# A change to a kernel

A Trainium2 kernel in Tile for eight cores. Each change is traced through the code before it is run; then its result is given, and at the end why.

## The inputs

From the reference program:

~~~python
D_MODEL = 1024
BATCH = 1
SEQ = 128
DEPTH = 2
DEC_BATCH = 1
DEC_SEQ = 512
PAST_LEN = 128
GRID_W = 64
POS_BASE = 10000.0
EPS = 1e-6
N_MOD = 9
D_FF = 2816
N_HEADS_A = 16
HEAD_DIM_A = 64
D_INNER_A = N_HEADS_A * HEAD_DIM_A
N_GROUPS_A = 2
D_STATE = 128
CONV_A = 5
SSD_CHUNK = 128
D_XBC = D_INNER_A + 2 * N_GROUPS_A * D_STATE
POOL_WINDOWS = (2, 4, 8, 16)
N_POOL_GROUPS = len(POOL_WINDOWS)
POOL_GROUP_DIM = 128
D_POOL = N_POOL_GROUPS * POOL_GROUP_DIM
D_IN_EVEN = D_INNER_A + D_XBC + 2 * N_HEADS_A + D_POOL
D_OUT_EVEN = D_INNER_A + D_POOL
N_HEADS_C = 8
MLP_CHUNK = 128
D_C = 1024
HEAD_DIM_C = D_C // N_HEADS_C
D_D = 1024
CONV_D = 31
D_IN_ODD = 2 * D_C + 2 * D_D
D_OUT_ODD = D_C + D_D
N_EVEN = (DEPTH + 1) // 2
N_ODD = DEPTH // 2
kernel_name = 'hybrid_ssd_pool_gmlp_conformer_diffusion_step'
_first_inputs = setup_float32
_narrow_inputs = setup_float32
~~~

The reference program's inputs, by name, type and shape, before any split over the cores:

~~~text
x_prompt: bfloat16 [1, 128, 1024]
x_sample: bfloat16 [1, 512, 1024]
c: bfloat16 [1, 1024]
state_ssd: bfloat16 [1, 1, 2, 16, 64, 128]
c_ctx: bfloat16 [1024]
w_mod: bfloat16 [2, 1024, 9216]
b_mod: bfloat16 [2, 9216]
norm_g: bfloat16 [2, 3, 1024]
ffn_w_gate: bfloat16 [2, 2, 1024, 2816]
ffn_w_up: bfloat16 [2, 2, 1024, 2816]
ffn_w_down: bfloat16 [2, 2, 2816, 1024]
ev_w_in: bfloat16 [1, 1024, 3104]
ev_conv_w: bfloat16 [1, 5, 1536]
ev_conv_b: bfloat16 [1, 1536]
ev_dt_bias: bfloat16 [1, 2, 16]
ev_a_log: bfloat16 [1, 2, 16]
ev_d_skip: bfloat16 [1, 16]
ev_ssd_norm_g: bfloat16 [1, 1024]
ev_pool_w: bfloat16 [1, 4, 128, 128]
ev_pool_scale: bfloat16 [1, 512]
ev_w_out: bfloat16 [1, 1536, 1024]
od_w_in: bfloat16 [1, 1024, 4096]
od_v_ln_g: bfloat16 [1, 1024]
od_v_ln_b: bfloat16 [1, 1024]
od_sp_w: bfloat16 [1, 8, 128, 128]
od_sp_b: bfloat16 [1, 8, 128]
od_dw_w: bfloat16 [1, 31, 1024]
od_dw_b: bfloat16 [1, 1024]
od_cn_g: bfloat16 [1, 1024]
od_cn_b: bfloat16 [1, 1024]
od_w_out: bfloat16 [1, 2048, 1024]
final_norm_g: bfloat16 [1024]
~~~

## The kernel

This version passes the check below. Parts that the changes do not touch are left out, as marked.

~~~python
import math
import numpy as np
import concourse.bass as bass
from concourse import mybir
BF = mybir.dt.bfloat16
F32 = mybir.dt.float32
I32 = mybir.dt.int32
ACT = mybir.ActivationFunctionType
OP = mybir.AluOpType
AX = mybir.AxisListType
ALL = ("core_a", "core_b", "hbm")
GROUPS = [list(range(8))]
D, FF, T = 1024, 2816, 640
FL = FF // 8
EPS = 1e-6
CHUNKS = (("A", 0, 384), ("B", 384, 640))
WINDOWS = (2, 4, 8, 16)
def input_shard_spec():
    return {
        "x_prompt": (None, None, ALL),
        "x_sample": (None, None, ALL),
        "c": (None, ALL),
# ... lines 23 to 42 left out
    }
def _segs(c0, c1):
    out = []
    if c0 < 128:
        out.append((0, 128 - c0, 0))
    if c1 > 128:
        out.append((max(c0, 128) - c0, c1 - c0, 1))
    return out
def _pos_table():
    q = D // 4
    freqs = np.exp(-math.log(10000.0) * np.arange(q, dtype=np.float32) / q).astype(np.float32)
    t = np.arange(512)
    ar = (t // 64).astype(np.float32)[:, None] * freqs
    ac = (t % 64).astype(np.float32)[:, None] * freqs
    pos = np.concatenate([np.sin(ar), np.cos(ar), np.sin(ac), np.cos(ac)], axis=-1)
    return np.ascontiguousarray(pos.T.astype(np.float32)).reshape(8, 128, 512)
def _band_table():
    def full(L, w):
        t = np.arange(L)
        lo = np.clip(t - w // 2, 0, L)
        hi = np.clip(t - w // 2 + w, 0, L)
        s = np.arange(L)[:, None]
        m = ((s >= lo) & (s < hi)).astype(np.float32) / (hi - lo).astype(np.float32)
        return m - np.eye(L, dtype=np.float32)
    out = np.zeros((8, 128, 6, 128), np.float32)
    for r in range(8):
# ... lines 69 to 75 left out
        out[r, :, 5] = b[256:384, 128:256]
    return out
def kernel(tc, ins, outs):
    nc = tc.nc
# ... lines 80 to 85 left out
    consts = np.stack([eye, tri, tri.T], axis=1)
    const_bf_d = nc.inline_tensor(np.ascontiguousarray(consts).astype(bf), name="const_bf")
    eye_d = nc.inline_tensor(eye, name="eye_f32")
    with (
        tc.sbuf_pool(name="per", bufs=1) as per,
# ... lines 91 to 93 left out
    ):
        V, S, P, PE = nc.vector, nc.scalar, nc.gpsimd, nc.tensor
        def mm(bufs=5):
            return ps.tile([128, 512], F32, name="mm", tag="mm", bufs=bufs)
        def ac(dt=F32, n=512):
            return ps.tile([128, n], dt, name="ac", tag="ac", bufs=3)
        last_pe = [None]
        def matmul(out, lhsT, rhs, start, stop):
            last_pe[0] = PE.matmul(out, lhsT, rhs, start=start, stop=stop)
        pending = []
        def pump(n=1):
            for _ in range(n):
                if not pending:
                    return
                inst = pending.pop(0)()
                if last_pe[0] is not None:
                    tc.add_manual_dep(
                        inst.ins,
                        last_pe[0].ins.name,
                        mybir.DependencyInfo(mybir.DependencyClass.Sync, mybir.DependencyReason.DATA),
                        reason="paced load",
                    )
        cb = per.tile([128, 3, 128], BF, name="cb")
        ident = cb[:, 0, :]
        identf = per.tile([128, 128], F32, name="identf")
        csb = per.tile([128, 2], BF, name="csb")
        nc.sync.dma_start(out=csb[:, 0:1], in_=ins["c_ctx"][:].unsqueeze(1))
        nc.sync.dma_start(out=csb[:, 1:2], in_=ins["c"][0, :].unsqueeze(1))
        wm = {}
        def load_wm(l, j0, j1):
            t = wk.tile([128, 3 * D], BF, name="wm", tag="wm", bufs=3)
            wm[(l, j0)] = t
            return nc.sync.dma_start(out=t[:], in_=ins["w_mod"][l, :, j0 * D:j1 * D])
        load_wm(0, 0, 3)
        nc.sync.dma_start(out=cb[:], in_=const_bf_d[:, :, :])
        xtok = per.tile([128, 5, 128], BF, name="xtok")
        nc.sync.dma_start(out=xtok[:, 0, :], in_=ins["x_prompt"][0])
        nc.sync.dma_start(out=xtok[:, 1:5, :], in_=ins["x_sample"][0].rearrange("(n p) d -> p n d", p=128))
        rows = per.tile([128, 128], BF, name="rows")
        V.memset(rows[:], 0.0)
        dsl = bass.ds(pid * 128, 128)
        nc.sync.dma_start(out=rows[0:6, :], in_=ins["norm_g"].rearrange("l s d -> (l s) d"))
        nc.sync.dma_start(out=rows[6:7, :], in_=ins["final_norm_g"][:].unsqueeze(0))
        nc.sync.dma_start(
            out=rows[7:25, :],
            in_=ins["b_mod"].rearrange("l (j d) -> (l j) d", d=D)[:, dsl],
        )
        pos = per.tile([128, 512], F32, name="pos")
        nc.sync.dma_start(
            out=pos[:], in_=pos_d[:, :, :].rearrange("r p t -> (r p) t")[bass.ds(pid * 128, 128), :]
        )
        grp = pid // 4
        nc.sync.dma_start(out=rows[25:30, :], in_=ins["ev_conv_w"][0][:, dsl])
        nc.sync.dma_start(out=rows[30:35, :], in_=ins["ev_conv_w"][0][:, bass.ds(grp * 128 + 1024, 128)])
        nc.sync.dma_start(out=rows[35:40, :], in_=ins["ev_conv_w"][0][:, bass.ds(grp * 128 + 1280, 128)])
        nc.sync.dma_start(out=rows[40:41, :], in_=ins["ev_conv_b"][:, dsl])
        nc.sync.dma_start(out=rows[41:42, :], in_=ins["ev_conv_b"][:, bass.ds(grp * 128 + 1024, 128)])
        nc.sync.dma_start(out=rows[42:43, :], in_=ins["ev_conv_b"][:, bass.ds(grp * 128 + 1280, 128)])
        nc.sync.dma_start(out=rows[43:44, :], in_=ins["ev_ssd_norm_g"][:, :])
        half = pid // 2
        nc.sync.dma_start(out=rows[44:45, :], in_=ins["ev_pool_scale"][:, bass.ds(half * 128, 128)])
        nc.sync.dma_start(out=rows[45:76, :], in_=ins["od_dw_w"][0])
        for i, nme in enumerate(("od_dw_b", "od_cn_g", "od_cn_b", "od_v_ln_g", "od_v_ln_b")):
            nc.sync.dma_start(out=rows[76 + i:77 + i, :], in_=ins[nme][:, :])
        nc.sync.dma_start(out=identf[:], in_=eye_d[:, :])
        ones = per.tile([128, 1], BF, name="ones")
        V.memset(ones[:], 1.0)
        wg, wu, wd = {}, {}, {}
        def decl_ffn(l, s):
            k = (l, s)
            wg[k] = per.tile([128, 8, FL], BF, name=f"wg{l}{s}", tag="wg", bufs=2)
            wu[k] = per.tile([128, 8, FL], BF, name=f"wu{l}{s}", tag="wu", bufs=2)
            wd[k] = per.tile([128, 3, D], BF, name=f"wd{l}{s}", tag="wd", bufs=2)
            def half_load(t, src, h):
                return lambda: nc.sync.dma_start(
                    out=t[:, 4 * h:4 * h + 4, :],
                    in_=src.rearrange("(k p) f -> p k f", p=128)[:, 4 * h:4 * h + 4, :],
                )
            res = []
            for h in range(2):
                res.append(half_load(wg[k], ins["ffn_w_gate"][l, s], h))
                res.append(half_load(wu[k], ins["ffn_w_up"][l, s], h))
            src = ins["ffn_w_down"][l, s]
            res.append(lambda: nc.sync.dma_start(
                out=wd[k][:, 0:2, :], in_=src[0:256, :].rearrange("(k p) f -> p k f", p=128)))
            res.append(lambda: nc.sync.dma_start(out=wd[k][0:96, 2, :], in_=src[256:352, :]))
            return res
        loads0 = decl_ffn(0, 0)
        for f in loads0[:4]:
            f()
        load_wm(0, 3, 6)
        for f in loads0[4:]:
            f()
        load_wm(0, 6, 9)
        wev = per.tile([128, 8, 4, 128], BF, name="wev", tag="wmi")
        wpd = per.tile([128, 8, 68], BF, name="wpd")
        wevo = per.tile([128, 2, D], BF, name="wevo", tag="wmo")
        evw = ins["ev_w_in"][0].rearrange("(k p) c -> p k c", p=128)
        ev_off = (pid * 128, pid * 128 + 1024, grp * 128 + 2048, grp * 128 + 2304)
        for q in range(4):
            pending.append(lambda q=q: nc.sync.dma_start(out=wev[:, :, q, :], in_=evw[:, :, bass.ds(ev_off[q], 128)]))
        pending.append(lambda: nc.sync.dma_start(out=wpd[:, :, 0:64], in_=evw[:, :, bass.ds(pid * 64 + 2592, 64)]))
        pending.append(lambda: nc.sync.dma_start(out=wpd[:, :, 64:66], in_=evw[:, :, bass.ds(pid * 2 + 2560, 2)]))
        pending.append(lambda: nc.sync.dma_start(out=wpd[:, :, 66:68], in_=evw[:, :, bass.ds(pid * 2 + 2576, 2)]))
        pending.append(lambda: nc.sync.dma_start(out=wevo[:, 0, :], in_=ins["ev_w_out"][0][bass.ds(pid * 128, 128), :]))
        pending.append(lambda: nc.sync.dma_start(
            out=wevo[:, 1, :], in_=ins["ev_w_out"][0][bass.ds(half * 128 + 1024, 128), :]))
        poolw = per.tile([64, 128], BF, name="poolw")
        pending.append(lambda: nc.sync.dma_start(
            out=poolw[:], in_=ins["ev_pool_w"][0].rearrange("g c d -> (g c) d")[bass.ds(pid * 64, 64), :]))
        band = per.tile([128, 6, 128], BF, name="band")
        pending.append(lambda: nc.sync.dma_start(
            out=band[:], in_=band_d[:, :, :, :].rearrange("r p a b -> (r p) a b")[bass.ds(pid * 128, 128), :, :]))
        dtb = per.tile([128, 4], BF, name="dtb")
        alog = per.tile([128, 4], BF, name="alog")
        pending.append(lambda: nc.sync.dma_start(
            out=dtb[:], in_=ins["ev_dt_bias"].rearrange("o d h -> (o d h)").partition_broadcast(128)))
        pending.append(lambda: nc.sync.dma_start(
            out=alog[:], in_=ins["ev_a_log"].rearrange("o d h -> (o d h)").partition_broadcast(128)))
        dsk = per.tile([128, 1], BF, name="dsk")
        for h in range(2):
            pending.append(lambda h=h: nc.sync.dma_start(
                out=dsk[64 * h:64 * h + 64, :], in_=ins["ev_d_skip"][0, h:h + 1].partition_broadcast(64)))
        h0 = per.tile([128, 2, 128], BF, name="h0")
        pending.append(lambda: nc.sync.dma_start(
            out=h0[:], in_=ins["state_ssd"][0, 0].rearrange("d h p n -> (h p) d n")))
        pending += decl_ffn(0, 1)
        for j in (0, 3, 6):
            pending.append(lambda j=j: load_wm(1, j, j + 3))
        n_before_l1 = len(pending)
        pending += decl_ffn(1, 0)
        wod = per.tile([128, 8, 4, 128], BF, name="wod", tag="wmi")
        wodo = per.tile([128, 2, D], BF, name="wodo", tag="wmo")
        odw = ins["od_w_in"][0].rearrange("(k p) c -> p k c", p=128)
        for q in range(4):
            pending.append(lambda q=q: nc.sync.dma_start(
                out=wod[:, :, q, :], in_=odw[:, :, bass.ds(pid * 128 + q * 1024, 128)]))
        for q in range(2):
            pending.append(lambda q=q: nc.sync.dma_start(
                out=wodo[:, q, :], in_=ins["od_w_out"][0][bass.ds(pid * 128 + q * 1024, 128), :]))
        spw = per.tile([128, 128], BF, name="spw")
        spb = per.tile([1, 128], BF, name="spb")
        vlb = per.tile([1, 128], BF, name="vlb")
        pending.append(lambda: nc.sync.dma_start(out=spw[:], in_=ins["od_sp_w"][0, 0]))
        pending.append(lambda: nc.sync.dma_start(out=spb[:], in_=ins["od_sp_b"][0]))
        pending.append(lambda: nc.sync.dma_start(out=vlb[:], in_=ins["od_v_ln_b"][:, :]))
        pending += decl_ffn(1, 1)
        def allgather(out, in_, pattern, stream):
            with tc.collective(replica_groups=GROUPS, shared_outs=[out], sems=1, stream=stream) as cc:
                n = cc.remote_dma_broadcast_einops(out, in_, remote_sem=cc.sems[0], repeat=pattern)
                cc.wait_inc(cc.sems[0], n, acquire=[out])
        def alltoall(out, in_, stream):
            with tc.collective(replica_groups=GROUPS, shared_outs=[out], sems=1, stream=stream) as cc:
                n = cc.remote_dma_broadcast_einops(
                    out, in_, remote_sem=cc.sems[0], rearrange="R p S f -> S p R f")
                cc.wait_inc(cc.sems[0], n, acquire=[out])
        def rsqrt(v, n, tag):
            y = wk.tile([128, n], F32, name="rs_y", tag="rs_y" + tag)
            t = wk.tile([128, n], F32, name="rs_t", tag="rs_t" + tag)
            V.tensor_scalar(t[:].bitcast(I32), v.bitcast(I32), 1, None, op0=OP.logical_shift_right)
            V.tensor_scalar(y[:].bitcast(I32), t[:].bitcast(I32), -1, 0x5F3759DF, op0=OP.mult, op1=OP.add)
            for _ in range(3):
                V.tensor_tensor(t[:], y[:], y[:], op=OP.mult)
                V.scalar_tensor_tensor(t[:], t[:], -0.5, v, op0=OP.mult, op1=OP.mult)
                V.scalar_tensor_tensor(y[:], t[:], 1.5, y[:], op0=OP.add, op1=OP.mult)
            return y
        def free_bcast(out_ps, col_of, n):
            for k in range(n):
                matmul(out_ps[:, k * 128:(k + 1) * 128], col_of(k).to_broadcast([128, 128]), identf[:], True, True)
        vec = per.tile([128, 128], F32, name="vec")
        pv = ac(BF, 1024)
        PE.transpose(pv[:, 0:128], rows[:], ident)
        V.tensor_copy(vec[:], pv[:, 0:128])
        scb = per.tile([128, 2], BF, name="scb")
        S.activation(scb[:], csb[:], ACT.Silu)
        mods = per.tile([128, 18, 2], F32, name="mods")
        aT = per.tile([128, 6, 2], F32, name="aT")
        gT = per.tile([128, 6, 2], F32, name="gT")
        shT = per.tile([128, 6, 2], BF, name="shT")
        def mod_part(l, js, stream="M"):
            nj = len(js)
            pm = ac()
            for i, j in enumerate(js):
                t = wm[(l, j - j % 3)]
                for s in range(8):
                    o = (s * nj + i) * 2
                    c0 = (j % 3) * D + s * 128
                    matmul(pm[:, o:o + 2], t[:, c0:c0 + 128], scb[:], True, True)
            mp = wk.tile([128, 8, nj * 2], F32, name="mp", tag="mp%d" % nj, bufs=1)
            mr = wk.tile([128, 8, nj * 2], F32, name="mr", tag="mr%d" % nj, bufs=1)
            V.tensor_copy(mp[:].rearrange("p a b -> p (a b)"), pm[:, 0:16 * nj])
            alltoall(mr[:], mp[:], stream)
            q0 = l * 9 + js[0]
            dst = mods[:, q0:q0 + nj, :]
            ms = wk.tile([128, nj * 2], F32, name="ms", tag="ms%d" % nj, bufs=1)
            V.tensor_reduce(ms[:], mr[:].rearrange("p r c -> p c r"), axis=AX.X, op=OP.add)
            V.tensor_tensor(
                dst, ms[:].rearrange("p (j c) -> p j c", c=2),
                vec[:, 7 + q0:7 + q0 + nj].unsqueeze(2).to_broadcast([128, nj, 2]), op=OP.add)
            for j in js:
                q, i = l * 9 + j, l * 3 + j // 3
                if j % 3 == 0:
                    V.tensor_copy(shT[:, i, :], mods[:, q, :])
                elif j % 3 == 1:
                    V.tensor_scalar(aT[:, i, :], mods[:, q, :], 1.0, vec[:, i:i + 1], op0=OP.add, op1=OP.mult)
                else:
                    V.tensor_scalar(gT[:, i, :], mods[:, q, :], 0.5 if j != 5 else 1.0, None, op0=OP.mult)
        mod_part(0, [0, 1, 2])
        xT = per.tile([128, T], F32, name="xT")
        px = ac(BF, 1024)
        for k in range(5):
            PE.transpose(px[:, k * 128:(k + 1) * 128], xtok[:, k, :], ident)
        V.tensor_copy(xT[:, 0:128], px[:, 0:128])
        V.tensor_tensor(xT[:, 128:640], px[:, 128:640], pos[:], op=OP.add)
        gathered = {}
        def send_x(i, ch):
            name, c0, c1 = ch
            W, n = c1 - c0, (c1 - c0) // 128
            sc = 2 if name == "A" else 0
            so = W + sc
            PW = so + 2 * n
            sq = wk.tile([128, W], BF, name="sq", tag="sq" + name, bufs=1)
            S.activation(sq[:], xT[:, c0:c1], ACT.Square)
            payf = xc.tile([128, PW // 2], F32, name="pay", tag="pay" + name)
            pay = payf[:].bitcast(BF)
            for a, b, cnd in _segs(c0, c1):
                V.tensor_scalar(pay[:, a:b], xT[:, c0 + a:c0 + b], aT[:, i, cnd:cnd + 1], None, op0=OP.mult)
            if sc:
                V.tensor_copy(pay[:, W:W + 2], shT[:, i, :])
            pss = ac()
            for k in range(n):
                matmul(pss[:, k:k + 1], sq[:, k * 128:(k + 1) * 128], ones[:], True, True)
            V.tensor_copy(payf[:, so // 2:so // 2 + n], pss[:, 0:n])
            xg = xc.tile([128, 8, PW // 2], F32, name="xg", tag="xg" + name)
            allgather(xg[:], payf[:], "R p f -> S p R f", name)
            gathered[name] = (xg, so)
        def norm_of(ch):
            name, c0, c1 = ch
            W, n = c1 - c0, (c1 - c0) // 128
            xg, so = gathered[name]
            v = wk.tile([128, n], F32, name="nv", tag="nv" + name)
            V.tensor_reduce(
                v[:], xg[:, :, so // 2:so // 2 + n].rearrange("p s c -> p c s"),
                axis=AX.X, op=OP.add)
            V.tensor_scalar(v[:], v[:], 1.0 / D, EPS, op0=OP.mult, op1=OP.add)
            y = rsqrt(v[:], n, name)
            pb = ac()
            free_bcast(pb, lambda k: y[:, k:k + 1], n)
            rb = wk.tile([128, W], F32, name="rb", tag="rb" + name)
            S.copy(rb[:], pb[:, 0:W])
            return xg[:].bitcast(BF), y, rb
        def proj(xg, lhs_of, M, N):
            p = mm()
            for k in range(8):
                matmul(p[0:M, 0:N], lhs_of(k), xg[:, k, 0:N], k == 0, k == 7)
            return p
        def send_y(i, ch, parts):
            name, c0, c1 = ch
            W = c1 - c0
            pt = xc.tile([128, 8, W], BF, name="pt", tag="pt" + name)
            for j in range(8):
                p = mm()
                for q, (lhs_of, rhs) in enumerate(parts):
                    matmul(p[:, 0:W], lhs_of(j), rhs, q == 0, q == len(parts) - 1)
                if j % 2:
                    V.tensor_copy(pt[:, j, :], p[:, 0:W])
                else:
                    S.copy(pt[:, j, :], p[:, 0:W])
                pump()
            rv = xc.tile([128, 8, W], BF, name="rv", tag="rv" + name)
            alltoall(rv[:], pt[:], name)
            p = ac()
            for r in range(8):
                matmul(p[:, 0:W], ident, rv[:, r, :], r == 0, r == 7)
            for a, b, cnd in _segs(c0, c1):
                V.scalar_tensor_tensor(
                    xT[:, c0 + a:c0 + b], p[:, a:b], gT[:, i, cnd:cnd + 1], xT[:, c0 + a:c0 + b],
                    op0=OP.mult, op1=OP.add)
        ffn_bias = {}
        def ffn(l, s, ch):
            name, c0, c1 = ch
            W = c1 - c0
            i = l * 3 + s * 2
            k = (l, s)
            xg, y, rb = norm_of(ch)
            N = W + (2 if name == "A" else 0)
            if name == "A":
                bias = wk.tile([128, 3, 2, 2], F32, name="fb", tag="fb")
                ffn_bias[k] = bias
            bias = ffn_bias[k]
            hs = []
            for f in range(3):
                M = 128 if f < 2 else 96
                pg = proj(xg, lambda kk: wg[k][:, kk, f * 128:f * 128 + M], M, N)
                pu = proj(xg, lambda kk: wu[k][:, kk, f * 128:f * 128 + M], M, N)
                if name == "A":
                    V.tensor_copy(bias[0:M, f, 0, :], pg[0:M, W:W + 2])
                    V.tensor_copy(bias[0:M, f, 1, :], pu[0:M, W:W + 2])
                t1 = wk.tile([128, W], BF, name="t1", tag="t1" + name)
                t2 = wk.tile([128, W], BF, name="t2", tag="t2" + name)
                V.tensor_tensor(t1[0:M, :], pg[0:M, 0:W], rb[0:M, :], op=OP.mult)
                V.tensor_tensor(t2[0:M, :], pu[0:M, 0:W], rb[0:M, :], op=OP.mult)
                sg = wk.tile([128, W], BF, name="sg", tag="sg" + name)
                h = wk.tile([128, W], BF, name="h%d" % f, tag="h%d%s" % (f, name), bufs=1)
                for a, b, cnd in _segs(c0, c1):
                    S.activation(sg[0:M, a:b], t1[0:M, a:b], ACT.Silu, bias=bias[0:M, f, 0, cnd:cnd + 1])
                    V.scalar_tensor_tensor(
                        h[0:M, a:b], t2[0:M, a:b], bias[0:M, f, 1, cnd:cnd + 1], sg[0:M, a:b],
                        op0=OP.add, op1=OP.mult)
                hs.append(h[0:M, :])
                pump(2)
            send_y(i, ch, [
                (lambda j, f=f: wd[k][0:hs[f].shape[0], f, j * 128:(j + 1) * 128], hs[f]) for f in range(3)])
        def even_mixer():
            i = 1
            diag = per.tile([128, 15, 128], BF, name="diag5")
            for q in range(15):
                P.tensor_scalar(diag[:, q, :], ident, vec[:, 25 + q:26 + q], None, op0=OP.mult)
            cin = per.tile([128, 3, 648], BF, name="cin")
            P.memset(cin[:], 0.0)
            zs = per.tile([128, T], BF, name="zs", tag="mx0")
            utok = per.tile([128, 5, 64], BF, name="utok")
            dtr = per.tile([128, 5, 4], F32, name="dtr")
            bias = per.tile([128, 4, 2], F32, name="evb")
            bpd = per.tile([128, 2, 68], F32, name="bpd")
            def cpos(t):
                return t + 2 if t < 128 else t + 6
            for ch in CHUNKS:
                name, c0, c1 = ch
                W = c1 - c0
                xg, y, rb = norm_of(ch)
                N = W + (2 if name == "A" else 0)
                for q in (1, 2, 3, 0):
# ... lines 427 to 429 left out
                    t1 = wk.tile([128, W], BF, name="t1", tag="t1" + name)
                    V.tensor_tensor(t1[:], p[:, 0:W], rb[:], op=OP.mult)
                    for a, b, cnd in _segs(c0, c1):
                        bq = bias[:, q, cnd:cnd + 1]
                        if q == 0:
                            S.activation(zs[:, c0 + a:c0 + b], t1[:, a:b], ACT.Silu, bias=bq)
                        else:
                            o = cpos(c0 + a)
                            S.activation(cin[:, q - 1, o:o + b - a], t1[:, a:b], ACT.Identity, bias=bq)
                if name == "A":
                    for cnd in range(2):
                        p = ac()
                        for k in range(8):
                            matmul(p[:, 0:68], xg[:, k, W + cnd:W + cnd + 1].to_broadcast([128, 128]),
# ... lines 444 to 446 left out
                for k2 in range(W // 128):
                    tt = c0 // 128 + k2
                    cnd = 0 if tt == 0 else 1
                    p = ac()
                    for k in range(8):
                        matmul(p[:, 0:68], xg[:, k, k2 * 128:(k2 + 1) * 128], wpd[:, k, :], k == 0, k == 7)
                    V.scalar_tensor_tensor(
                        utok[:, tt, :], p[:, 0:64], y[:, k2:k2 + 1], bpd[:, cnd, 0:64], op0=OP.mult, op1=OP.add)
                    V.scalar_tensor_tensor(
                        dtr[:, tt, :], p[:, 64:68], y[:, k2:k2 + 1], bpd[:, cnd, 64:68], op0=OP.mult, op1=OP.add)
                pump(3)
            xbc = per.tile([128, 3, T], BF, name="xbc")
            for g in (1, 2, 0):
                for t0, t1_ in ((0, 128), (128, 640)):
                    p = mm()
                    L = t1_ - t0
# ... lines 463 to 467 left out
            pooled = per.tile([64, T], BF, name="pooled")
# ... lines 469 to 483 left out
            yp = per.tile([128, T], BF, name="yp", tag="mx4")
# ... lines 485 to 488 left out
            aneg = per.tile([128, 4], F32, name="aneg")
            S.activation(aneg[:], alog[:], ACT.Exp)
            V.tensor_scalar(aneg[:], aneg[:], -1.0, None, op0=OP.mult)
            dt = per.tile([128, 5, 4], F32, name="dt")
            e = per.tile([128, 5, 4], F32, name="dte")
# ... lines 494 to 498 left out
            av = per.tile([128, 5, 4], F32, name="av")
            V.tensor_tensor(av[:], dt[:], aneg[:].unsqueeze(1).to_broadcast([128, 5, 4]), op=OP.mult)
            ah = per.tile([128, 5, 4], BF, name="ah")
            al = per.tile([128, 5, 4], BF, name="al")
# ... lines 503 to 508 left out
            nacs = per.tile([128, 5, 4], F32, name="nacs")
# ... lines 510 to 516 left out
            H = {}
            hf = wk.tile([128, 128], BF, name="Hst", tag="Hst", bufs=8)
            hb = wk.tile([128, 128], BF, name="Hst", tag="Hst", bufs=8)
# ... lines 520 to 522 left out
            st_out = per.tile([128, 2, 128], BF, name="st_out")
            sall = per.tile([128, 8, 2, 128], BF, name="sall")
            M_, CE, xds, sts, decE = {}, {}, {}, {}, {}
            for tt in range(5):
# ... lines 527 to 530 left out
                btok = wk.tile([128, 128], BF, name="btok", tag="btok")
# ... lines 532 to 538 left out
                dec = wk.tile([128, 4], F32, name="dec", tag="dec")
                dE = wk.tile([128, 4], F32, name="dE", tag="dE", bufs=5)
# ... lines 541 to 549 left out
                seg = wk.tile([128, 4, 128], F32, name="seg", tag="seg", bufs=1)
# ... lines 551 to 553 left out
                lm = wk.tile([128, 4, 128], BF, name="lm", tag="lm")
                S.activation(lm[:], seg[:], ACT.Exp)
                if tt > 0:
                    Eb = wk.tile([128, 4, 128], BF, name="Eb", tag="Eb")
                    S.activation(Eb[:].rearrange("p j t -> p (j t)"), pb[:], ACT.Exp)
                    ce = wk.tile([128, 4, 128], BF, name="ce", tag="ce", bufs=4)
# ... lines 560 to 563 left out
                sm = wk.tile([128, 2, 128], BF, name="sm", tag="sm")
                V.tensor_tensor(sm[:], psc[:, 0:128].unsqueeze(1).to_broadcast([128, 2, 128]), cb[:, 1:3, :], op=OP.mult)
                Mt = wk.tile([128, 4, 128], BF, name="Mt", tag="Mt", bufs=5)
# ... lines 567 to 570 left out
                xd = wk.tile([128, 4, 64], BF, name="xd", tag="xd", bufs=5)
                xdd = wk.tile([128, 4, 64], BF, name="xdd", tag="xdd")
# ... lines 573 to 585 left out
                else:
                    matmul(pst[:, 0:256], btok[:], xdd[:].rearrange("p j c -> p (j c)"), True, True)
                    sv = wk.tile([128, 4, 64], F32, name="sv", tag="sv", bufs=4)
# ... lines 589 to 597 left out
            for tt in (1, 2, 3):
                nh = wk.tile([128, 128], BF, name="Hst", tag="Hst", bufs=8)
# ... lines 600 to 604 left out
            for tt in (4, 3, 2):
                nh = wk.tile([128, 128], BF, name="Hst", tag="Hst", bufs=8)
# ... lines 607 to 611 left out
            yz = per.tile([128, T], BF, name="yz", tag="mx1")
            ysq = per.tile([128, T], BF, name="ysq", tag="mx2")
            pss = ac()
            for tt in range(5):
                tk = slice(tt * 128, (tt + 1) * 128)
                py = mm()
                for h in range(2):
                    ops = []
                    for d in range(2):
                        j = 2 * d + h
                        ops.append((xds[tt][:, j, :], M_[tt][:, j, :]))
                        if tt > 0:
                            ops.append((H[(d, tt)][:, h * 64:(h + 1) * 64], CE[tt][:, j, :]))
                    for q, (l_, r_) in enumerate(ops):
                        matmul(py[64 * h:64 * h + 64, 0:128], l_, r_, q == 0, q == len(ops) - 1)
                yf = wk.tile([128, 128], F32, name="yf", tag="yf")
                V.scalar_tensor_tensor(yf[:], xbc[:, 0, tk], dskf[:], py[:, 0:128], op0=OP.mult, op1=OP.add)
# ... lines 629 to 631 left out
            sp = per.tile([128, 5], F32, name="evsp")
            sr = per.tile([128, 8, 5], F32, name="evsr")
            V.tensor_copy(sp[:], pss[:, 0:5])
            allgather(sr[:], sp[:], "R p f -> S p R f", "M")
            v = per.tile([128, 5], F32, name="evv")
# ... lines 637 to 639 left out
            yn = per.tile([128, T], BF, name="yn", tag="mx3")
            for ch in CHUNKS:
                name, c0, c1 = ch
                pb = ac()
                free_bcast(pb, lambda k: y[:, c0 // 128 + k:c0 // 128 + k + 1], (c1 - c0) // 128)
                V.scalar_tensor_tensor(yn[:, c0:c1], yz[:, c0:c1], vec[:, 43:44], pb[:, 0:c1 - c0],
                                       op0=OP.mult, op1=OP.mult)
                send_y(i, ch, [
# ... lines 648 to 651 left out
        def odd_mixer():
            i = 4
            dw = per.tile([128, 31], F32, name="dwh")
            V.tensor_scalar(dw[:], vec[:, 45:76], 0.5, None, op0=OP.mult)
            diag = per.tile([128, 31, 128], BF, name="diag31")
            for q in range(31):
                P.tensor_scalar(diag[:, q, :], ident, dw[:, q:q + 1], None, op0=OP.mult)
            cin = per.tile([128, 700], BF, name="cin2")
            P.memset(cin[:], 0.0)
            ug = per.tile([128, T], BF, name="ug", tag="mx0")
            vg = per.tile([128, T], BF, name="vg", tag="mx1")
            bias = per.tile([128, 4, 2], F32, name="odb")
            bh = per.tile([128, 2], F32, name="odbh")
            pw = ac(BF, 1024)
            PE.transpose(pw[:, 0:128], spw[:], ident)
            spT = per.tile([128, 128], BF, name="spT")
            V.tensor_copy(spT[:], pw[:, 0:128])
            prs = ac()
            matmul(prs[0:1, 0:128], ones[:], spT[:], True, True)
            rsb = per.tile([1, 2, 128], BF, name="rsb")
            V.tensor_copy(rsb[:, 0, :], prs[0:1, 0:128])
            V.tensor_tensor(rsb[:, 1, :], prs[0:1, 0:128], rsb[:, 0, :], op=OP.subtract)
            one_row = per.tile([1, 128], BF, name="one_row")
            V.memset(one_row[:], 1.0)
            pbt = ac()
            matmul(pbt[:, 0:128], vlb[:], rsb[:, 0, :], True, False)
            matmul(pbt[:, 0:128], vlb[:], rsb[:, 1, :], False, False)
            matmul(pbt[:, 0:128], one_row[:], spb[:], False, True)
            BT = per.tile([128, 128], F32, name="BT")
            V.tensor_copy(BT[:], pbt[:, 0:128])
            def cpos(t):
                return t + 15 if t < 128 else t + 45
            vT, vstat = {}, {}
            for ch in CHUNKS:
# ... lines 686 to 688 left out
                N = W + (2 if name == "A" else 0)
                gat = wk.tile([128, W], BF, name="gat", tag="gat" + name, bufs=1)
                tht = wk.tile([128, W], BF, name="tht", tag="tht" + name, bufs=1)
                for q in (1, 2, 3, 0):
# ... lines 693 to 697 left out
                    t1 = wk.tile([128, W], BF, name="t1", tag="t1" + name)
                    V.tensor_tensor(t1[:], p[:, 0:W], rb[:], op=OP.mult)
                    for a, b, cnd in _segs(c0, c1):
                        bq = bias[:, q, cnd:cnd + 1]
                        if q < 2:
                            dst = ug if q == 0 else vg
                            S.activation(dst[:, c0 + a:c0 + b], t1[:, a:b], ACT.Gelu_apprx_tanh, bias=bq)
                        elif q == 2:
                            S.activation(gat[:, a:b], t1[:, a:b], ACT.Identity, bias=bq)
                        else:
                            S.activation(tht[:, a:b], t1[:, a:b], ACT.Tanh, bias=bh[:, cnd:cnd + 1], scale=0.5)
                            o = cpos(c0 + a)
                            V.scalar_tensor_tensor(cin[:, o:o + b - a], tht[:, a:b], 1.0, gat[:, a:b],
                                                   op0=OP.add, op1=OP.mult)
                    if q == 1:
                        vsq = wk.tile([128, W], BF, name="vsq", tag="vsq" + name, bufs=1)
# ... lines 714 to 718 left out
                        vs = wk.tile([128, 2 * n], F32, name="vs", tag="vs" + name, bufs=1)
                        V.tensor_copy(vs[:], pst[:, 0:2 * n])
                        vr = wk.tile([128, 8, 2 * n], F32, name="vr", tag="vr" + name, bufs=1)
# ... lines 722 to 725 left out
                        vt = wk.tile([128, n, 128], BF, name="vt", tag="vt" + name, bufs=1)
# ... lines 727 to 729 left out
            def ln_stats(stat, n, tag):
                s = wk.tile([128, n, 2], F32, name="ln_s", tag="ln_s" + tag)
                V.tensor_reduce(s[:].rearrange("p n c -> p (n c)"), stat.rearrange("p r c -> p c r"), axis=AX.X, op=OP.add)
                V.tensor_scalar(s[:], s[:], 1.0 / D, None, op0=OP.mult)
                v = wk.tile([128, n], F32, name="ln_v", tag="ln_v" + tag)
                V.tensor_tensor(v[:], s[:, :, 0], s[:, :, 0], op=OP.mult)
                V.tensor_tensor(v[:], s[:, :, 1], v[:], op=OP.subtract)
                V.tensor_scalar(v[:], v[:], 0.0, EPS, op0=OP.max, op1=OP.add)
                y = rsqrt(v[:], n, tag)
                nm = wk.tile([128, n], F32, name="ln_m", tag="ln_m" + tag)
                V.scalar_tensor_tensor(nm[:], s[:, :, 0], -1.0, y[:], op0=OP.mult, op1=OP.mult)
                return y, nm
            y2 = per.tile([128, T], BF, name="y2")
            y2q = per.tile([128, T], BF, name="y2q", tag="mx2")
            yd = per.tile([128, T], BF, name="yd", tag="mx3")
            yc = per.tile([128, T], BF, name="yc", tag="mx4")
            cr = {}
            for ch in CHUNKS:
# ... lines 748 to 762 left out
                cs = wk.tile([128, 2 * n], F32, name="cs", tag="cs" + name, bufs=1)
                V.tensor_copy(cs[:], pst[:, 0:2 * n])
                c_r = wk.tile([128, 8, 2 * n], F32, name="cr", tag="cr" + name, bufs=1)
                allgather(c_r[:], cs[:], "R p f -> S p R f", name)
                cr[name] = c_r
            for ch in CHUNKS:
# ... lines 769 to 771 left out
                vn = wk.tile([128, n, 128], BF, name="vn", tag="vn" + name, bufs=1)
# ... lines 773 to 777 left out
                tv = wk.tile([128, n, 128], F32, name="tv", tag="tv" + name, bufs=1)
# ... lines 779 to 782 left out
            for ch in CHUNKS:
# ... lines 784 to 789 left out
                tn = wk.tile([128, W], F32, name="tn", tag="tn" + name, bufs=1)
                V.tensor_tensor(tn[:], pr[:, 0:W], y2[:, c0:c1], op=OP.mult)
                V.tensor_tensor(tn[:], pn[:, 0:W], tn[:], op=OP.add)
                S.activation(yd[:, c0:c1], tn[:], ACT.Silu, bias=vec[:, 78:79], scale=vec[:, 77:78])
                send_y(i, ch, [
                    (lambda j: wodo[:, 0, j * 128:(j + 1) * 128], yc[:, c0:c1]),
# ... lines 796 to 798 left out
        def finish(ch):
            name, c0, c1 = ch
            W, n = c1 - c0, (c1 - c0) // 128
            sq = wk.tile([128, W], BF, name="sq", tag="sq" + name, bufs=1)
            S.activation(sq[:], xT[:, c0:c1], ACT.Square)
            xf = wk.tile([128, W], BF, name="xf", tag="xf" + name, bufs=1)
            V.tensor_scalar(xf[:], xT[:, c0:c1], vec[:, 6:7], None, op0=OP.mult)
            payf = xc.tile([128, W // 2 + n], F32, name="payf", tag="pay" + name)
            pay = payf[:].bitcast(BF)
            pt = ac(BF, 1024)
            for k in range(n):
                PE.transpose(pt[:, k * 128:(k + 1) * 128], xf[:, k * 128:(k + 1) * 128], ident)
            V.tensor_copy(pay[:, 0:W], pt[:, 0:W])
            pss = ac()
            for k in range(n):
                matmul(pss[:, k:k + 1], sq[:, k * 128:(k + 1) * 128], ones[:], True, True)
            V.tensor_copy(payf[:, W // 2:W // 2 + n], pss[:, 0:n])
            xg = xc.tile([128, 8, W // 2 + n], F32, name="xgf", tag="xg" + name)
            allgather(xg[:], payf[:], "R p f -> S p R f", name)
            v = wk.tile([128, n], F32, name="nv", tag="nv" + name)
            V.tensor_reduce(v[:], xg[:, :, W // 2:W // 2 + n].rearrange("p s c -> p c s"),
                            axis=AX.X, op=OP.add)
            V.tensor_scalar(v[:], v[:], 1.0 / D, EPS, op0=OP.mult, op1=OP.add)
            y = rsqrt(v[:], n, name)
            ob = xc.tile([128, n, 8, 128], BF, name="ob", tag="pt" + name)
            for k in range(n):
                src = xg[:].bitcast(BF)[:, :, k * 128:(k + 1) * 128]
                if k % 2:
                    S.activation(ob[:, k], src, ACT.Copy, scale=y[:, k:k + 1])
                else:
                    V.tensor_scalar(ob[:, k], src, y[:, k:k + 1], None, op0=OP.mult)
                tt = c0 // 128 + k
                dst = outs[0][0] if tt == 0 else outs[1][0, (tt - 1) * 128:tt * 128, :]
                nc.sync.dma_start(out=dst, in_=ob[:, k].rearrange("p r d -> p (r d)"))
        dskf = per.tile([128, 1], F32, name="dskf")
        for ch in CHUNKS:
            send_x(0, ch)
        for ch in CHUNKS:
            ffn(0, 0, ch)
            if ch[0] == "A":
                mod_part(0, [3, 4, 5, 6, 7, 8])
            send_x(1, ch)
        V.tensor_copy(dskf[:], dsk[:])
        even_mixer()
        for ch in CHUNKS:
            ffn(0, 1, ch)
            if ch[0] == "A":
                mod_part(1, list(range(9)))
            send_x(3, ch)
        for ch in CHUNKS:
            ffn(1, 0, ch)
            send_x(4, ch)
        odd_mixer()
        for ch in CHUNKS:
            ffn(1, 1, ch)
            finish(ch)
        assert not pending, len(pending)
~~~

## The check

Each version is built for the chip and then run in the instruction-level simulator with its race detector on. The run must end, and the outputs must be finite and agree with the reference within bounds. A version can fail by a data race, a semaphore race, a deadlock, NaN or inf, wrong values, a read of memory that it has not written, or a refusal by the build. The simulator fills memory that was never written with NaN and refuses most reads of bytes that still belong to an earlier tile. Tile gives a tile its slot at its first write; tiles of one tag take their slots in the order in which the code first writes them, while other ready work may be reordered; a deadlock over slots is found when the kernel is built.

## Change 1, to the kernel above

~~~diff
--- before.py
+++ after.py
@@ -101,11 +101,18 @@
         def matmul(out, lhsT, rhs, start, stop):
             last_pe[0] = PE.matmul(out, lhsT, rhs, start=start, stop=stop)
         pending = []
+        issued = [0]
+        marks = {}
+        def mark(name):
+            marks[name] = len(pending)
+        def need(name):
+            pump(marks[name] - issued[0])
         def pump(n=1):
             for _ in range(n):
                 if not pending:
                     return
                 inst = pending.pop(0)()
+                issued[0] += 1
                 if last_pe[0] is not None:
                     tc.add_manual_dep(
                         inst.ins,
@@ -118,46 +125,50 @@
         identf = per.tile([128, 128], F32, name="identf")
         csb = per.tile([128, 2], BF, name="csb")
         nc.sync.dma_start(out=csb[:, 0:1], in_=ins["c_ctx"][:].unsqueeze(1))
-        nc.sync.dma_start(out=csb[:, 1:2], in_=ins["c"][0, :].unsqueeze(1))
+        nc.scalar.dma_start(out=csb[:, 1:2], in_=ins["c"][0, :].unsqueeze(1))
         wm = {}
         def load_wm(l, j0, j1):
             t = wk.tile([128, 3 * D], BF, name="wm", tag="wm", bufs=3)
             wm[(l, j0)] = t
             return nc.sync.dma_start(out=t[:], in_=ins["w_mod"][l, :, j0 * D:j1 * D])
         load_wm(0, 0, 3)
-        nc.sync.dma_start(out=cb[:], in_=const_bf_d[:, :, :])
-        xtok = per.tile([128, 5, 128], BF, name="xtok")
-        nc.sync.dma_start(out=xtok[:, 0, :], in_=ins["x_prompt"][0])
-        nc.sync.dma_start(out=xtok[:, 1:5, :], in_=ins["x_sample"][0].rearrange("(n p) d -> p n d", p=128))
-        rows = per.tile([128, 128], BF, name="rows")
+        rows = per.tile([32, 128], BF, name="rows")
+        rows2 = per.tile([64, 128], BF, name="rows2")
         V.memset(rows[:], 0.0)
+        V.memset(rows2[:], 0.0)
         dsl = bass.ds(pid * 128, 128)
-        nc.sync.dma_start(out=rows[0:6, :], in_=ins["norm_g"].rearrange("l s d -> (l s) d"))
-        nc.sync.dma_start(out=rows[6:7, :], in_=ins["final_norm_g"][:].unsqueeze(0))
+        nc.scalar.dma_start(out=cb[:], in_=const_bf_d[:, :, :])
+        nc.scalar.dma_start(out=rows[0:6, :], in_=ins["norm_g"].rearrange("l s d -> (l s) d"))
+        nc.scalar.dma_start(out=rows[6:7, :], in_=ins["final_norm_g"][:].unsqueeze(0))
         nc.sync.dma_start(
             out=rows[7:25, :],
             in_=ins["b_mod"].rearrange("l (j d) -> (l j) d", d=D)[:, dsl],
         )
+        xtok = per.tile([128, 5, 128], BF, name="xtok")
+        nc.scalar.dma_start(out=xtok[:, 0, :], in_=ins["x_prompt"][0])
+        nc.scalar.dma_start(out=xtok[:, 1:5, :], in_=ins["x_sample"][0].rearrange("(n p) d -> p n d", p=128))
         pos = per.tile([128, 512], F32, name="pos")
         nc.sync.dma_start(
             out=pos[:], in_=pos_d[:, :, :].rearrange("r p t -> (r p) t")[bass.ds(pid * 128, 128), :]
         )
+        nc.scalar.dma_start(out=identf[:], in_=eye_d[:, :])
         grp = pid // 4
-        nc.sync.dma_start(out=rows[25:30, :], in_=ins["ev_conv_w"][0][:, dsl])
-        nc.sync.dma_start(out=rows[30:35, :], in_=ins["ev_conv_w"][0][:, bass.ds(grp * 128 + 1024, 128)])
-        nc.sync.dma_start(out=rows[35:40, :], in_=ins["ev_conv_w"][0][:, bass.ds(grp * 128 + 1280, 128)])
-        nc.sync.dma_start(out=rows[40:41, :], in_=ins["ev_conv_b"][:, dsl])
-        nc.sync.dma_start(out=rows[41:42, :], in_=ins["ev_conv_b"][:, bass.ds(grp * 128 + 1024, 128)])
-        nc.sync.dma_start(out=rows[42:43, :], in_=ins["ev_conv_b"][:, bass.ds(grp * 128 + 1280, 128)])
-        nc.sync.dma_start(out=rows[43:44, :], in_=ins["ev_ssd_norm_g"][:, :])
         half = pid // 2
-        nc.sync.dma_start(out=rows[44:45, :], in_=ins["ev_pool_scale"][:, bass.ds(half * 128, 128)])
-        nc.sync.dma_start(out=rows[45:76, :], in_=ins["od_dw_w"][0])
-        for i, nme in enumerate(("od_dw_b", "od_cn_g", "od_cn_b", "od_v_ln_g", "od_v_ln_b")):
-            nc.sync.dma_start(out=rows[76 + i:77 + i, :], in_=ins[nme][:, :])
-        nc.sync.dma_start(out=identf[:], in_=eye_d[:, :])
         ones = per.tile([128, 1], BF, name="ones")
         V.memset(ones[:], 1.0)
+        def late_rows():
+            q = nc.sync
+            q.dma_start(out=rows2[0:5, :], in_=ins["ev_conv_w"][0][:, dsl])
+            q.dma_start(out=rows2[5:10, :], in_=ins["ev_conv_w"][0][:, bass.ds(grp * 128 + 1024, 128)])
+            q.dma_start(out=rows2[10:15, :], in_=ins["ev_conv_w"][0][:, bass.ds(grp * 128 + 1280, 128)])
+            q.dma_start(out=rows2[15:16, :], in_=ins["ev_conv_b"][:, dsl])
+            q.dma_start(out=rows2[16:17, :], in_=ins["ev_conv_b"][:, bass.ds(grp * 128 + 1024, 128)])
+            q.dma_start(out=rows2[17:18, :], in_=ins["ev_conv_b"][:, bass.ds(grp * 128 + 1280, 128)])
+            q.dma_start(out=rows2[18:19, :], in_=ins["ev_ssd_norm_g"][:, :])
+            q.dma_start(out=rows2[19:20, :], in_=ins["ev_pool_scale"][:, bass.ds(half * 128, 128)])
+            q.dma_start(out=rows2[20:51, :], in_=ins["od_dw_w"][0])
+            for i, nme in enumerate(("od_dw_b", "od_cn_g", "od_cn_b", "od_v_ln_g", "od_v_ln_b")):
+                q.dma_start(out=rows2[51 + i:52 + i, :], in_=ins[nme][:, :])
         wg, wu, wd = {}, {}, {}
         def decl_ffn(l, s):
             k = (l, s)
@@ -181,10 +192,10 @@
         loads0 = decl_ffn(0, 0)
         for f in loads0[:4]:
             f()
-        load_wm(0, 3, 6)
-        for f in loads0[4:]:
-            f()
-        load_wm(0, 6, 9)
+        pending.append(loads0[4])
+        pending.append(loads0[5])
+        pending.append(lambda: load_wm(0, 3, 6))
+        pending.append(lambda: load_wm(0, 6, 9))
         wev = per.tile([128, 8, 4, 128], BF, name="wev", tag="wmi")
         wpd = per.tile([128, 8, 68], BF, name="wpd")
         wevo = per.tile([128, 2, D], BF, name="wevo", tag="wmo")
@@ -217,11 +228,14 @@
         h0 = per.tile([128, 2, 128], BF, name="h0")
         pending.append(lambda: nc.sync.dma_start(
             out=h0[:], in_=ins["state_ssd"][0, 0].rearrange("d h p n -> (h p) d n")))
+        mark("ev")
         pending += decl_ffn(0, 1)
+        mark("f01")
         for j in (0, 3, 6):
             pending.append(lambda j=j: load_wm(1, j, j + 3))
-        n_before_l1 = len(pending)
+        mark("m1")
         pending += decl_ffn(1, 0)
+        mark("f10")
         wod = per.tile([128, 8, 4, 128], BF, name="wod", tag="wmi")
         wodo = per.tile([128, 2, D], BF, name="wodo", tag="wmo")
         odw = ins["od_w_in"][0].rearrange("(k p) c -> p k c", p=128)
@@ -237,7 +251,9 @@
         pending.append(lambda: nc.sync.dma_start(out=spw[:], in_=ins["od_sp_w"][0, 0]))
         pending.append(lambda: nc.sync.dma_start(out=spb[:], in_=ins["od_sp_b"][0]))
         pending.append(lambda: nc.sync.dma_start(out=vlb[:], in_=ins["od_v_ln_b"][:, :]))
+        mark("od")
         pending += decl_ffn(1, 1)
+        mark("f11")
         def allgather(out, in_, pattern, stream):
             with tc.collective(replica_groups=GROUPS, shared_outs=[out], sems=1, stream=stream) as cc:
                 n = cc.remote_dma_broadcast_einops(out, in_, remote_sem=cc.sems[0], repeat=pattern)
@@ -252,7 +268,7 @@
             t = wk.tile([128, n], F32, name="rs_t", tag="rs_t" + tag)
             V.tensor_scalar(t[:].bitcast(I32), v.bitcast(I32), 1, None, op0=OP.logical_shift_right)
             V.tensor_scalar(y[:].bitcast(I32), t[:].bitcast(I32), -1, 0x5F3759DF, op0=OP.mult, op1=OP.add)
-            for _ in range(3):
+            for _ in range(2):
                 V.tensor_tensor(t[:], y[:], y[:], op=OP.mult)
                 V.scalar_tensor_tensor(t[:], t[:], -0.5, v, op0=OP.mult, op1=OP.mult)
                 V.scalar_tensor_tensor(y[:], t[:], 1.5, y[:], op0=OP.add, op1=OP.mult)
@@ -262,8 +278,12 @@
                 matmul(out_ps[:, k * 128:(k + 1) * 128], col_of(k).to_broadcast([128, 128]), identf[:], True, True)
         vec = per.tile([128, 128], F32, name="vec")
         pv = ac(BF, 1024)
-        PE.transpose(pv[:, 0:128], rows[:], ident)
-        V.tensor_copy(vec[:], pv[:, 0:128])
+        PE.transpose(pv[:, 0:32], rows[:], ident[0:32, 0:32])
+        V.tensor_copy(vec[:, 0:25], pv[:, 0:25])
+        def late_vec():
+            pv = ac(BF, 1024)
+            PE.transpose(pv[:, 0:64], rows2[:], ident[0:64, 0:64])
+            V.tensor_copy(vec[:, 25:81], pv[:, 0:56])
         scb = per.tile([128, 2], BF, name="scb")
         S.activation(scb[:], csb[:], ACT.Silu)
         mods = per.tile([128, 18, 2], F32, name="mods")
@@ -327,7 +347,11 @@
             xg = xc.tile([128, 8, PW // 2], F32, name="xg", tag="xg" + name)
             allgather(xg[:], payf[:], "R p f -> S p R f", name)
             gathered[name] = (xg, so)
+            normed[name] = compute_norm(ch)
+        normed = {}
         def norm_of(ch):
+            return normed[ch[0]]
+        def compute_norm(ch):
             name, c0, c1 = ch
             W, n = c1 - c0, (c1 - c0) // 128
             xg, so = gathered[name]
@@ -359,7 +383,6 @@
                     V.tensor_copy(pt[:, j, :], p[:, 0:W])
                 else:
                     S.copy(pt[:, j, :], p[:, 0:W])
-                pump()
             rv = xc.tile([128, 8, W], BF, name="rv", tag="rv" + name)
             alltoall(rv[:], pt[:], name)
             p = ac()
@@ -401,14 +424,14 @@
                         h[0:M, a:b], t2[0:M, a:b], bias[0:M, f, 1, cnd:cnd + 1], sg[0:M, a:b],
                         op0=OP.add, op1=OP.mult)
                 hs.append(h[0:M, :])
-                pump(2)
+                pump(3 if name == "A" else 2)
             send_y(i, ch, [
                 (lambda j, f=f: wd[k][0:hs[f].shape[0], f, j * 128:(j + 1) * 128], hs[f]) for f in range(3)])
         def even_mixer():
             i = 1
             diag = per.tile([128, 15, 128], BF, name="diag5")
             for q in range(15):
-                P.tensor_scalar(diag[:, q, :], ident, vec[:, 25 + q:26 + q], None, op0=OP.mult)
+                S.activation(diag[:, q, :], ident, ACT.Copy, scale=vec[:, 25 + q:26 + q])
             cin = per.tile([128, 3, 648], BF, name="cin")
             P.memset(cin[:], 0.0)
             zs = per.tile([128, T], BF, name="zs", tag="mx0")
@@ -655,7 +678,7 @@
             V.tensor_scalar(dw[:], vec[:, 45:76], 0.5, None, op0=OP.mult)
             diag = per.tile([128, 31, 128], BF, name="diag31")
             for q in range(31):
-                P.tensor_scalar(diag[:, q, :], ident, dw[:, q:q + 1], None, op0=OP.mult)
+                S.activation(diag[:, q, :], ident, ACT.Copy, scale=dw[:, q:q + 1])
             cin = per.tile([128, 700], BF, name="cin2")
             P.memset(cin[:], 0.0)
             ug = per.tile([128, T], BF, name="ug", tag="mx0")
@@ -833,22 +856,31 @@
         dskf = per.tile([128, 1], F32, name="dskf")
         for ch in CHUNKS:
             send_x(0, ch)
+        pump(4)
         for ch in CHUNKS:
             ffn(0, 0, ch)
             if ch[0] == "A":
+                late_rows()
+                late_vec()
                 mod_part(0, [3, 4, 5, 6, 7, 8])
             send_x(1, ch)
+        need("ev")
         V.tensor_copy(dskf[:], dsk[:])
         even_mixer()
+        need("f01")
         for ch in CHUNKS:
             ffn(0, 1, ch)
             if ch[0] == "A":
+                need("m1")
                 mod_part(1, list(range(9)))
             send_x(3, ch)
+        need("f10")
         for ch in CHUNKS:
             ffn(1, 0, ch)
             send_x(4, ch)
+        need("od")
         odd_mixer()
+        need("f11")
         for ch in CHUNKS:
             ffn(1, 1, ch)
             finish(ch)
~~~

### Trace

1. The hunks, in order.
   - `issued`, `marks`, `mark` and `need` are added, and `pump` counts its pops.
   - Loads of `csb` column 1, `cb`, `norm_g`, `final_norm_g`, `xtok` and `identf` move to the scalar queue.
   - `rows` shrinks to [32,128]. A new `rows2` [64,128] is filled by `late_rows()`.
   - `loads0[4]`, `loads0[5]` and two `load_wm(0, ..)` go into `pending`, and marks follow.
   - `rsqrt` does 2 rounds.
   - The `vec` transpose splits in two (PSUM tag `ac`).
   - `norm_of` becomes a lookup, and `compute_norm` runs inside `send_x` (tags `nv`, `rs_y`, `rs_t`, `rb`, `ac`).
   - `pump()` leaves `send_y`, and `ffn` pumps 3 or 2.
   - The `diag` builds move from GpSimd to ScalarE.
   - The main sequence gains `pump(4)`, `late_rows`, `late_vec` and five `need` calls.

2. Count of `pending`. First come `loads0[4]`, `loads0[5]`, `wm(0,3)` and `wm(0,6)`, making 4. The even-mixer loads are 4 (`wev`), 3 (`wpd`), 2 (`wevo`), `poolw`, `band`, 2 (`dtb`, `alog`), 2 (`dsk`) and `h0`, making 16, so `marks["ev"]` = 20. `decl_ffn` returns 4+2 = 6, so f01 = 26. Then m1 = 29, f10 = 35, od = 35+4+2+3 = 44 and f11 = 50. No `pump` runs before the last mark, so `len(pending)` equals the total appended at each mark.

3. Pops by trip. `pump(4)` brings `issued` to 4, so `wd[(0,0)]` and both `wm(0,..)` loads are written before `ffn(0,0,A)` and `mod_part(0, [3..8])`. Chunk A pops 9 (13) and chunk B pops 6 (19). `need("ev")` pops 1 (20), ahead of `V.tensor_copy(dskf[:], dsk[:])` and `even_mixer`. Two printed `pump(3)` calls give 26, and `need("f01")` pops none. `ffn(0,1,A)` reaches at least 35 and B at least 41. `ffn(1,0,A)` pops what is left of the 50, at most 9. Each later `need` gets a negative or zero count, and an empty range is harmless. Unprinted pumps in the even mixer could only move loads earlier, while the needs hold the lower bound. The final `assert not pending` is met because `need("f11")` covers all 50.

4. Could a paced load wait on its own consumer? Tag `wm` has 3 slots: (0,0), (0,3), (0,6). The loads `wm(1,0)`, `wm(1,3)` and `wm(1,6)` are entries 27 to 29, popped after both `mod_part(0, ..)` calls have read the old tiles. Tag `wg` has 2 slots. (1,0) replaces (0,0), whose last reader is `ffn(0,0,B)`; (1,1) replaces (0,1), whose last reader is `ffn(0,1,B)`. `wod` shares `wmi` with `wev`, and entries 36 to 41 come after `even_mixer`. The extra edge points to `last_pe[0]`, always a matmul already traced. No cycle forms.

5. `mod_part` looks up `wm[(l, j - j % 3)]`, a key now set only when the lambda runs. For l=0 the keys (0,3) and (0,6) are set by `pump(4)`. For l=1, `need("m1")` guarantees all three.

6. Row mapping. `rows` holds 6 + 1 + 18 = 25 rows, copied to `vec[:, 0:25]`. In `rows2`, rows 0-14 are the conv weights (vec 25-39), 15-17 the bias (40-42), 18 the norm gain (43), 19 the pool scale (44), 20-50 `od_dw_w` (45-75) and 51-55 the last five (76-80). `pv[:, 0:56]` into `vec[:, 25:81]` is 56 columns on each side. Printed readers at 25+q, 43, 45:76, 77 and 78 match.

7. Is any `vec` column read before it exists? Before `late_vec` the readers are `vec[:, i:i+1]` with i=0 and `vec[:, 7+q0:..]` with q0=0, all below 25. `late_vec` precedes the even mixer. Unwritten columns 81 to 127 have no printed reader.

8. Transpose shapes: `rows` [32,128] with `ident[0:32, 0:32]` gives [128,32], and `rows2` [64,128] with a 64x64 identity gives [128,64]. Both memsets cover the whole tile before the partial DMAs, so transposed rows 25-31 and 56-63 are zeros, not NaN. The Trainium skill (PSUM page) says a 2-byte transpose writes pairs of slots as words; 32 and 64 are even and contiguous from column 0, so no element is misplaced. The bf16 tile is one 2 KiB bank and takes an ordinary `ac` slot.

9. Scalar-queue DMAs: none uses `pid` in its address; the `pid`-dependent loads stay on `nc.sync`. The DMA page of the Trainium skill treats plain copies from ACT as HWDGE, as from SP. Completion between the two queues is unordered, but each reader waits through its tile's tracked writes. `csb` columns 0 and 1 arrive from two queues into disjoint elements. The page's note on read-modify-write below 512 B concerns such neighbours, but it does not say that the neighbour's bytes are rewritten; small doubt remains.

10. `diag` on ScalarE: `S.activation(.., ACT.Copy, scale=vec[:, 25+q:26+q])` has a [128,1] fp32 scale, which the ScalarE page allows as a pointer operand. Input and output are bf16 in SBUF. For compute, GpSimd keeps only the `cin` memsets.

11. Do early norms hold stale data? `normed["A"]` is replaced in `send_x(1, A)` only after `ffn(0,0,A)` took it. `ffn(0,0,B)` reads key "B", written by `send_x(0,B)`. The same holds at 3 and 4, and `finish` is preceded by `ffn(1,1,..)`.

    This exposes a gap: `ffn(1,1)` has no printed `send_x(5, ..)` in the main sequence. `odd_mixer` has unprinted tail lines after its `send_y`, and the even mixer likewise; an earlier version also needed a fresh `gathered` there. If `send_x(5, ch)` sits in those lines, the loop order decides that B is refreshed before use, which any order inside the mixer satisfies.

12. A follow-up to step 11: could such an in-mixer `send_x(.., A)` in the loop over `CHUNKS` disturb B still in progress? `compute_norm(A)` writes only A-tagged tiles and `normed["A"]`, while the even mixer's `free_bcast` lambda uses its own local `y`. Its last printed loop over chunks comes after all projection readers of `xg`. No slot wait turns back on itself.

13. `compute_norm` places the `pb` broadcast after the allgather wait, so TensorE waits there sooner. Every core traces the same collective sequence, and `send_x` has already sent its own payload before that wait. Nothing sent later is needed to complete it.

14. `rsqrt` accuracy: the seed is off by at most about 3.4%. One round gives about 1.5·e², or 0.17%, and the second about 5e-6, well below bf16 rounding (about 4e-3). The fp32 rounding of the integer seed adds only about 1e-5 before the rounds.

15. Space: `rows` keeps 256 B per partition and `rows2` adds 256 B. Pool depths are partly unprinted, so no total can be formed.

16. Forecast: no fault follows from the printed lines. The riskiest new accesses are the delayed `wm` and `wd` reads, closed by `pump(4)` and `need("m1")`, and the early reads of `vec`, closed by `late_vec()` standing before `even_mixer()`. The version should run and agree with the reference.

Verdict before the run: it passes the check (chance of passing: 88 in 100).

### Result

The version passed the check.

## Why change 1 passed

A near version read memory that it had not written, or went out of bounds:

~~~text
concourse.bass_interp.WorkerFailure: Worker process crashed during simulation: 1 (exit code 1), 2 (exit code 1), 3 (exit code 1), 4 (exit code 1), 5 (exit code 1), 6 (exit code 1), 7 (exit code 1), 8 (exit code 1)
Worker 1 raised RuntimeError: Attempt to read data for sbuf tensor dsk_145 (id: 25) accessed memory that's uninitialized
(The other workers' errors are in this exception's `raised`, and on stderr.)
~~~

From that version to this one (the hunks that bear on the fault; one other is left out):

~~~diff
--- before.py
+++ after.py
@@ -102,4 +102,10 @@
             last_pe[0] = PE.matmul(out, lhsT, rhs, start=start, stop=stop)
         pending = []
+        issued = [0]
+        marks = {}
+        def mark(name):
+            marks[name] = len(pending)
+        def need(name):
+            pump(marks[name] - issued[0])
         def pump(n=1):
             for _ in range(n):
@@ -107,4 +113,5 @@
                     return
                 inst = pending.pop(0)()
+                issued[0] += 1
                 if last_pe[0] is not None:
                     tc.add_manual_dep(
@@ -222,9 +229,12 @@
         pending.append(lambda: nc.sync.dma_start(
             out=h0[:], in_=ins["state_ssd"][0, 0].rearrange("d h p n -> (h p) d n")))
+        mark("ev")
         pending += decl_ffn(0, 1)
+        mark("f01")
         for j in (0, 3, 6):
             pending.append(lambda j=j: load_wm(1, j, j + 3))
-        n_before_l1 = len(pending)
+        mark("m1")
         pending += decl_ffn(1, 0)
+        mark("f10")
         wod = per.tile([128, 8, 4, 128], BF, name="wod", tag="wmi")
         wodo = per.tile([128, 2, D], BF, name="wodo", tag="wmo")
@@ -413,5 +425,5 @@
                         op0=OP.add, op1=OP.mult)
                 hs.append(h[0:M, :])
-                pump(3 if name == "A" else 1)
+                pump(3 if name == "A" else 2)
             send_y(i, ch, [
                 (lambda j, f=f: wd[k][0:hs[f].shape[0], f, j * 128:(j + 1) * 128], hs[f]) for f in range(3)])
@@ -853,15 +865,21 @@
                 mod_part(0, [3, 4, 5, 6, 7, 8])
             send_x(1, ch)
+        need("ev")
         V.tensor_copy(dskf[:], dsk[:])
         even_mixer()
+        need("f01")
         for ch in CHUNKS:
             ffn(0, 1, ch)
             if ch[0] == "A":
+                need("m1")
                 mod_part(1, list(range(9)))
             send_x(3, ch)
+        need("f10")
         for ch in CHUNKS:
             ffn(1, 0, ch)
             send_x(4, ch)
+        need("od")
         odd_mixer()
+        need("f11")
         for ch in CHUNKS:
             ffn(1, 1, ch)
~~~

The weakest place is a consumer traced before its paced load. Tile derives waits from accesses already traced, so a load still in `pending` gives its reader nothing to wait for. The deciding rule comes from the code's order; the message shows the consequence.

`V.tensor_copy(dskf[:], dsk[:])` reads `dsk`, whose two loads are entries 18 and 19: 4 initial entries, then 4 `wev`, 3 `wpd`, 2 `wevo`, `poolw`, `band`, `dtb`, `alog`, then `dsk` twice, and `h0` at 20.

In the near version `pump(4)`, three `pump(3)` and three `pump(1)` had popped 4 + 9 + 3 = 16 when the copy was traced. Neither `dsk` load existed yet, which fits the message naming `dsk_145`; that the reader is this copy is likely, since the message names no instruction.

Here `pump(3 if name == "A" else 2)` pops 4 + 9 + 6 = 19, so both loads are already traced, and `need("ev")` pops the 20th. With the old pacing `need("ev")` alone would have popped four and covered the copy (not run). The other `need` calls pop nothing on the printed counts and serve as lower bounds. Before the change, `pump()` in `send_y` and `pump(2)` in `ffn` gave 14 pops per `ffn` chunk, 28 before the copy, with only 16 even-mixer loads queued first.

The trace in hindsight. The forecast was right. Step 3 decided it: 19 pops, then `need("ev")` ahead of the copy; its counts up to the copy hold and it quotes the copy from `dsk`, though step 16 ranks other reads as riskiest.
False steps:
- Step 1, "five `need` calls": there are six (ev, f01, m1, f10, od, f11).
- Step 5, "a key now set only when the lambda runs": (0,0) is set at once by `load_wm(0, 0, 3)`.
- Step 12, "writes only A-tagged tiles": `pb = ac()` takes the shared PSUM tag `ac`.
Steps 11 and 12 guess at left-out mixer tails, and step 10's "keeps only the `cin` memsets" rests partly on left-out lines. The pass settles step 15's space, and step 9's doubt for the check, not for a chip.

To carry over. When loads are issued from a paced queue and the pacing changes, count the pops up to each first reader, and look for a line that forces the remaining loads out before that reader is traced.
